# A change to a kernel

A Trainium2 kernel in raw Bass. Each change is traced through the code before it is run; then its result is given, and at the end why.

## The inputs

From the reference program:

~~~python
D_MODEL = 1024
BATCH = 1
SEQ = 256
DEPTH = 2
DEC_BATCH = 8
DEC_SEQ = 1
PAST_LEN = 1024
PAGE_SIZE = 128
N_ATTN_LAYERS = (DEPTH + 1) // 2
N_SSM_LAYERS = DEPTH // 2
RMS_EPS = 1e-6
MLA_HEADS = 16
QK_NOPE = 64
QK_ROPE = 32
V_DIM = 64
Q_RANK = 384
KV_RANK = 256
MLA_IN = Q_RANK + KV_RANK + QK_ROPE
ROPE_THETA = 10000.0
ATTN_SCALE = (QK_NOPE + QK_ROPE) ** -0.5
Q_BLOCK = 128
D_INNER = 2 * D_MODEL
SSM_HEAD_DIM = 64
SSM_HEADS = D_INNER // SSM_HEAD_DIM
SSM_GROUPS = 4
D_STATE = 128
CONV_W = 4
CONV_DIM = D_INNER + 2 * SSM_GROUPS * D_STATE
SSM_IN = D_INNER + CONV_DIM + SSM_HEADS
SSD_CHUNK = 128
DT_MIN = 0.001
DT_MAX = 0.1
D_FF = 2816
N_EXPERTS = 8
TOP_K = 2
D_FF_EXPERT = 2816
kernel_name = 'hybrid_mla_mamba2_moe_adaln_step'
F32 = jnp.float32
~~~

## The kernel

This version passes the check below. Parts that the changes do not touch are left out, as marked.

~~~python
from contextlib import ExitStack
import concourse.bass as bass
from concourse import mybir
F32 = mybir.dt.float32
I32 = mybir.dt.int32
ALU = mybir.AluOpType
ACT = mybir.ActivationFunctionType
AX = mybir.AxisListType.X
ds = bass.ds
P = 128
D = 1024
DC = D // P
TP = 256
NB = 8
T = TP + NB
TOKS = [(0, 128), (128, 128), (256, NB)]
EPS = 1e-6
H = 16
NOPE, ROPE, VD = 64, 32, 64
QK = NOPE + ROPE
QR, KVR = 384, 256
QC, KC = QR // P, KVR // P
SCALE = QK ** -0.5
PAST, PAGE = 1024, 128
NPG = PAST // PAGE
DI = 2048
IC = DI // P
SH, SP_, SG, SN = 32, 64, 4, 128
HG = SH // SG
# ... lines 30 to 33 left out
NE = 8
CAPH, CAPL = 128, 64
CAPS = CAPH + CAPL
ROUNDS = -(-T // CAPH)
NP = NE // 2
# ... lines 39 to 64 left out
    before = len(range(t % MS, MOE, NS)) if t % MS < NS else 0
# ... lines 66 to 68 left out
C_ID, C_ONE, C_U, C_UX, C_CAUSAL, C_IOTA = 0, 128, 256, 384, 512, 640
# ... lines 70 to 73 left out
C_SEL = C_TIE + NE
C_TOK = C_SEL + 9
C_ALL = C_TOK + 3
V_BADA, V_GMIX, V_GFFN = 0, 96, 112
# ... lines 78 to 83 stand in the diff
    return 16 * (n // NS + 1)
def ada1_pairs(h):
    return range(h * 12 // H, (h + 1) * 12 // H)
def build(nc, a, o):
    ctx = ExitStack()
    def sb(name, shape, dt=F32, c=None):
        return (c or ctx).enter_context(nc.sbuf_tensor(name, shape, dt))
    def sem(name):
        return ctx.enter_context(nc.semaphore(name))
    bank = [ctx.enter_context(nc.psum_tensor(f"bank{i}", [P, 512], F32)) for i in range(8)]
# ... lines 94 to 101 left out
    small = sb("small", [P, DC, NB])
    eps = sb("eps", [P, 2])
    ring = sb("ring", [P, NS, SLOT])
    ident = cst[:, C_ID:C_ID + P]
    ones = cst[:, C_ONE:C_ONE + P]
# ... lines 107 to 115 left out
    wkvb = sb("wkvb", [P, KC, 2 * D], c=c1)
    latcache = sb("latcache", [P, 4, NPG, KVR + ROPE], c=c1)
    wqb = latcache[:, 0:2, :, :].rearrange("p a b c -> p (a b c)")[:, 0:QC * H * QK].rearrange(
# ... lines 119 to 151 left out
    pages = sb("pages", [1, NB * NPG], I32, c=c1)
# ... lines 153 to 155 left out
    c2 = ExitStack()
    actT = sb("actT", [P, FC, T], c=c2)
# ... lines 158 to 163 stand in the diff
    convbuf = sb("convbuf", [P, 4 * (3 + T) + 2 * TP], c=c3)
    raw = convbuf[:, 0:4 * (3 + T)].rearrange("p (u t) -> p u t", u=4)
    acc = convbuf[:, 4 * (3 + T):].rearrange("p (u t) -> p u t", u=2)
    coff = convbuf[:, 0:8 * P].rearrange("p (u q t) -> p u q t", u=2, q=4)
    ecum = convbuf[:, 8 * P:12 * P].rearrange("p (q t) -> p q t", q=4)
    stT = sb("stT", [P, CVC, NB, 3], c=c3)
    usbuf = sb("usbuf", [P, CVC, 3 + 3 * NB], c=c3)
    usv = usbuf[:, :, :].rearrange("p c t -> p (c t)")
    tail = usv[:, 0:CVC * (3 + NB)].rearrange("p (c t) -> p c t", c=CVC)
    usy = usv[:, CVC * (3 + NB):CVC * (3 + 2 * NB)].rearrange("p (c t) -> p c t", c=CVC)
    ust = usv[:, CVC * (3 + 2 * NB):].rearrange("p (c t) -> p c t", c=CVC)
    btok = usv[:, 0:2 * P].rearrange("p (t n) -> p t n", t=2)
    cbT = usv[:, 2 * P:4 * P].rearrange("p (t n) -> p t n", t=2)
    dtbuf = sb("dtbuf", [P, 3, T], c=c3)
    dtw, dta, dtb = (dtbuf[:, i, :] for i in range(3))
    hin = dtbuf[:, :, :].rearrange("p i t -> p (i t)")[:, 0:512]
    dtT = sb("dtT", [P, T], c=c3)
# ... lines 181 to 187 stand in the diff
    segs = sb("segs", [P, 32 * P], c=c3)
# ... lines 189 to 195 stand in the diff
    st = sb("st", [P, 2, IC, SN], c=c3)
    wide = sb("wide", [P, 4 * T], c=c3)
    uout = wide[:, 0:8 * SN].rearrange("p (c n) -> p c n", c=8)
# ... lines 199 to 209 stand in the diff
    comb = sb("comb", [P, 3, NE], c=c4)
    slotix = sb("slotix", [P, 3, NE], c=c4)
    r1 = sb("r1", [P, 3], c=c4)
    r2 = sb("r2", [P, 3], c=c4)
    cnt = sb("cnt", [P, NE], c=c4)
# ... lines 215 to 238 left out
    yeH = sb("yeH", [P, D], c=c4)
    yeL = sb("yeL", [P, D], c=c4)
    ringx = sb("ringx", [P, MS - NS, SLOT], c=c4)
    hrow = nc.dram_tensor("hrow", [T, D], F32, kind="Internal").ap()
    hgrow = sb("hgrow", [P, 2, D], c=c4)
    rowix = [sb(f"rowix{i}", [P, 1], I32, c=c4) for i in range(2)]
# ... lines 245 to 258 stand in the diff
      heads_copied heads_turned lora_products lora_scalar lora_vector osamp_copied router_done start_in
      start_turned weights_ready zeroed""".split()
    s = {name: sem(name) for name in names}
    ring_ready = [sem(f"ring_ready{i}") for i in range(NS)]
# ... lines 263 to 269 stand in the diff
    wg0 = a["ffn_w_gate"][0].rearrange("(c p) n -> p c n", p=P)
    wu0 = a["ffn_w_up"][0].rearrange("(c p) n -> p c n", p=P)
# ... lines 272 to 299 left out
    def _(sp):
        def fill(slot, dst, src):
            sp.dma_start(dst, src).then_inc(ring_ready[slot], 16)
        def fill8(n, dst_cols, src, extra=0):
            sp.wait_ge(s["units"], extra * 2 + unit(n - NS))
            fill(n % NS, slot8(n)[:, 0:src.shape[1], 0:dst_cols], src)
        def ada(layer, base, first, last):
            for j in range(2 * (last - first)):
                n = base + j
                if n >= NS:
                    sp.wait_ge(s["units"], unit(n - NS))
                col = 512 * (first + j // 2)
                fill(n % NS, slot4(n), wada[layer, :, 4 * (j % 2):4 * (j % 2) + 4, col:col + 512])
        sp.dma_start(cn[0:1, :], a["c_prompt"]).then_inc(s["start_in"], 16)
        sp.dma_start(cn[1:9, :], a["c_sample"]).then_inc(s["start_in"], 16)
        sp.dma_start(cst[:], a["consts"]).then_inc(s["start_in"], 16)
        sp.dma_start(vn[0:96, 0, :], a["b_ada"].rearrange("l (r p) -> (l r) p", p=P)).then_inc(s["vecs_in"], 16)
        sp.dma_start(vn[96:112, 0, :], a["norm_mix_g"].rearrange("l (r p) -> (l r) p", p=P)).then_inc(s["vecs_in"], 16)
        sp.dma_start(vn[112:128, 0, :], a["norm_ffn_g"].rearrange("l (r p) -> (l r) p", p=P)).then_inc(s["vecs_in"], 16)
        sp.dma_start(vn[0:96, 1, :], a["ssm_conv_w"][0].rearrange("k (r p) -> (k r) p", p=P)).then_inc(s["vecs_in"], 16)
        sp.dma_start(vn[96:120, 1, :], a["ssm_conv_b"][0].rearrange("(r p) -> r p", p=P)).then_inc(s["vecs_in"], 16)
        sp.dma_start(vn[120:128, 1, :], a["norm_final_g"].rearrange("(r p) -> r p", p=P)).then_inc(s["vecs_in"], 16)
        sp.dma_start(vn[0:3, 2, :], a["mla_q_norm_g"][0].rearrange("(r p) -> r p", p=P)).then_inc(s["vecs_in"], 16)
        sp.dma_start(vn[3:5, 2, :], a["mla_kv_norm_g"][0].rearrange("(r p) -> r p", p=P)).then_inc(s["vecs_in"], 16)
        sp.dma_start(vn[5:21, 2, :], a["ssm_norm_g"][0].rearrange("(r p) -> r p", p=P)).then_inc(s["vecs_in"], 16)
        sp.dma_start(xn[:, 0:2, :], a["x_prompt"][0].rearrange("(c p) d -> p c d", p=P)).then_inc(s["x_in"], 16)
        sp.dma_start(xn[0:NB, 2, :], a["x_sample"].rearrange("b s d -> (b s) d")).then_inc(s["x_in"], 16)
        ada(0, ADA0, 0, 4)
        for j, w in enumerate((256, 256, 160)):
            fill8(IN0 + j, w, win0[:, :, 256 * j:256 * j + w])
        ada(0, ADAR, 4, 12)
# ... lines 331 to 337 stand in the diff
            load_pages(sp, b, lat_of(b), rope_of(b))
        sp.wait_ge(s["olat_group"], 2)
        with sp.Fori(0, 2) as i:
            for j in range(4):
                for w, src in enumerate((wg0, wu0)):
                    fill8(GU + 2 * j + w, 256, src[:, :, ds(i * 1024 + 256 * j, 256)], i * NS)
        for j in range(8, 11):
            for w, src in enumerate((wg0, wu0)):
# ... lines 346 to 355 left out
        for j in range(8):
            n = WOUT + j
            sp.wait_ge(s["units"], unit(n - NS))
            fill(n % NS, ring[:, n % NS, :].rearrange("p (c n) -> p c n", c=IC), wout_d[:, :, P * j:P * (j + 1)])
        sp.wait_ge(s["router_done"], 4)
        rounds = sp.value_load(rnd[0:1, 0:1], min_val=1, max_val=ROUNDS)
        with sp.Fori(0, rounds) as r:
            for p in range(NP):
                expert = {"heavy": sp.value_load(ids[0:1, p:p + 1], min_val=0, max_val=NE - 1),
                          "light": sp.value_load(ids[0:1, NP + p:NP + p + 1], min_val=0, max_val=NE - 1)}
                for tile in MOE_TILES[p * (MT // NP):(p + 1) * (MT // NP)]:
                    _, who, kind, g, i = tile
# ... lines 368 to 372 left out
                    else:
                        rows = SLOT // width
                        src = (mg if kind == "gate" else mu)[ds(e, 1), :, rows * i:rows * (i + 1), f0:f0 + width]
                    sp.wait_ge(s["moe_used"], r * MT + (t + 1))
                    sp.dma_start(moe_slot(t).rearrange("p (c n) -> p c n", c=rows),
                                 src.rearrange("a p c n -> (a p) c n")).then_inc(moe_ready[t % MS], 16)
    @block.gpsimd
# ... lines 380 to 395 stand in the diff
                g.wait_ge(s["ada_turned"], 24)
            if b == 0:
# ... lines 398 to 406 left out
                g.dma_start(o[5][0].rearrange("b s r -> (b s) r"), ltok[0:NB, 2, KVR:]).then_inc(s["out_done"], 16)
        g.wait_ge(s["out_done"], 64)
# ... lines 409 to 437 stand in the diff
        g.wait_ge(s["rows_out"], 48)
        g.wait_ge(s["router_done"], 4)
# ... lines 440 to 449 left out
        for t in range(2):
            g.wait_ge(s["yout_scalar"], t + 1)
            g.wait_ge(s["rows_copied"], DC + 6 + t + 1)
            g.dma_start(o[0][0, t * P:(t + 1) * P, :], yout[:, t, :]).then_inc(s["out_done"], 16)
        g.wait_ge(s["yout_scalar"], 3)
        g.wait_ge(s["rows_copied"], DC + 9)
# ... lines 456 to 458 left out
    def _(pe):
        mm = pe.matmul
        def tile_ready(n, more=0):
            pe.wait_ge(ring_ready[n % NS], more + ready_value(n))
        def square_sum(k, c):
            pe.wait_ge(s["sq_ready"], k * DC + c + 1)
            mm(bank[SQUARES[k]][:, 0:T], ones, squares(k, c), start=c == 0, stop=c == DC - 1).then_inc(s["ss_ready"], 1)
# ... lines 466 to 472 left out
        pe.wait_ge(s["vecs_in"], 144)
# ... lines 474 to 492 left out
        def ada_turn(u, out, copied):
            pe.wait_ge(s["ada_copied"], copied)
            for q in range(4):
                m = mm(out[q], adaS[:, u, q * P:(q + 1) * P], cst[:, C_SEL:C_SEL + 9], start=True, stop=True)
            m.then_inc(s["ada_turned"], 1)
        for c in range(DC):
            square_sum(0, c)
        pe.wait_ge(s["cond_silu"], 1)
# ... lines 501 to 524 left out
        for b_, c_, n_ in ((6, QC, KC), (5, 0, QC)):
            for k in range(n_):
# ... lines 527 to 533 stand in the diff
            for k in range(KC):
# ... lines 535 to 538 left out
        for t, (t0, tn) in enumerate(TOKS):
# ... lines 540 to 634 left out
        for g_ in range(2):
# ... lines 636 to 762 left out
        for c in (DC - 2, DC - 1):
# ... lines 764 to 770 stand in the diff
                m = pe.transpose(bank[4 + n][:, 24 * c:24 * c + 24], stn[:, cc * P:(cc + 1) * P], ident[0:24, 0:24])
# ... lines 772 to 774 left out
        for k in range(DC):
            m = mm(bank[6][0:SH, 0:T], slot8(DTW)[:, k, 0:SH], hT[:, k, :], start=k == 0, stop=k == DC - 1)
# ... lines 777 to 798 left out
        pe.wait_ge(s["us_silu"], 1)
        for n in range(2):
# ... lines 801 to 804 left out
            m.then_inc(s["heads_turned"], 1)
        pe.wait_ge(s["weights_ready"], 2)
        W17 = 2 * NB + 1
        for h in range(SH):
            m = mm(bank[7][(h % 2) * 64:(h % 2) * 64 + 64, W17 * (h // 2):W17 * (h // 2 + 1)], ident[0:SH, h:h + 1].to_broadcast([SH, 64]),
                   exr[0:SH, :], start=True, stop=True)
        m.then_inc(s["heads_turned"], 1)
# ... lines 812 to 826 stand in the diff
                if t == 0 and g_ > 0:
                    pe.wait_ge(s["y_ready"], 2 * g_)
                for q in range(4):
# ... lines 830 to 836 stand in the diff
            for t in range(2):
                m = mm(bank[7][:, (2 + t) * P:(3 + t) * P], bcT[:, g_, t * P:(t + 1) * P], bcT[:, SG + g_, t * P:(t + 1) * P], start=True, stop=True)
# ... lines 839 to 853 left out
            mm(bank[7][:, :], btok[:, 0, :], xdt[:, 2, :], start=True, stop=True).then_inc(s["hin_done"], 1)
            pe.wait_ge(s["hin_copied"], g_ + 1)
# ... lines 856 to 859 left out
            m.then_inc(s["hlast_done"], 1)
            for half in range(2):
                pe.wait_ge(s["seg_ready"], 4 * g_ + 2 * half + 2)
                pe.wait_ge(s["coff_ready"], 2 * g_ + half + 1)
                b_ = bank[4 + half]
                for q in range(4):
# ... lines 866 to 869 left out
                    mm(b_[rows, c0_:c0_ + P], xdt[:, 0, x0], gseg[:, half, 0, q, :], start=True, stop=True, skip_group_check=True)
# ... lines 871 to 889 stand in the diff
                m = mm(bank[4 + t][0:tn, 0:NE], hT[:, k, t0:t0 + tn], wr[:, k, :], start=k == 0, stop=k == DC - 1)
# ... lines 891 to 893 left out
        for n in range(6):
            t, half = n // 2, n % 2
            tn = TOKS[t][1]
            if n >= 4:
                pe.wait_ge(s["rows_copied"], DC + n - 3)
# ... lines 899 to 901 left out
            m.then_inc(s["rows_turned"], 1)
# ... lines 903 to 913 left out
        pe.wait_ge(s["rows_copied"], DC + 6)
# ... lines 915 to 1043 left out
        for n in range(6):
# ... lines 1045 to 1052 left out
            m.then_inc(s["rows_turned"], 1)
    @block.scalar
    def _(act):
        f = act.activation
        def square(k, c):
            if k == 1 and c >= QC + KC:
                act.wait_ge(s["ss_ready"], k * DC + c - (QC + KC) + 1)
            f(squares(k, c), xT[:, c, :], ACT.Square).then_inc(s["sq_ready"], 1)
        def deviation(k):
            act.wait_ge(s["ss_ready"], (k + 1) * DC)
            f(rvar[:], bank[SQUARES[k]][:, 0:T], ACT.Sqrt, scale=1.0 / D, bias=eps[:, 0:1]).then_inc(s["std_ready"], 1)
        def shift_in(k, layer, shift):
            for c in range(DC):
                act.wait_ge(s["h_scaled"], k * (DC + 1) + c + 2)
                f(hT[:, c, 0:TP], hT[:, c, 0:TP], ACT.Identity, bias=mod[:, layer, shift * DC + c, 0:1]).then_inc(s["h_ready"], 1)
# ... lines 1068 to 1073 stand in the diff
                    act.wait_ge(s["rows_copied"], c + 1)
                square(k, c)
# ... lines 1076 to 1079 left out
        f(scT[:, :, 0:9], bank[4][:, 0:9 * DC].rearrange("p (c n) -> p c n", c=DC), ACT.Silu).then_inc(s["cond_silu"], 1)
        norm_act(0, 0, 0)
        for m in range(6):
            act.wait_ge(s["units"], unit(IN0 + m // 2, m % 2))
            if m < 5:
                f(projT[:, m, :], bank[m % 4][:, 0:T], ACT.Copy).then_inc(s["in0_copied"], 1)
            else:
                f(krT[64:96, 0, :], bank[m % 4][64:96, 0:T], ACT.Copy).then_inc(s["in0_copied"], 1)
        act.wait_ge(s["in0_copied"], 6)
        f(hT[:, 0:5, :], projT[:], ACT.Square).then_inc(s["lora_scalar"], 1)
        for i, (b_, width) in enumerate(((6, KVR), (5, QR))):
            act.wait_ge(s["lora_products"], 2 + i)
            f(hT[:, b_, :], bank[b_][:, 0:T], ACT.Sqrt, scale=1.0 / width, bias=eps[:, 0:1]).then_inc(s["lora_scalar"], 1)
        for n in range(4):
            act.wait_ge(s["v_done"], n + 1)
            f(vtok[:, n // 2, 512 * (n % 2):512 * (n % 2 + 1)], bank[n][:], ACT.Copy).then_inc(s["v_copied"], 1)
        for h in range(H):
            act.wait_ge(s["q_done"], h + 1)
            f(qT[0:QK, h, :], bank[h % 2][0:QK, 0:T], ACT.Copy).then_inc(s["q_copied"], 1)
            act.wait_ge(s["k_done"], h + 1)
            f(kT[0:NOPE, h, :], bank[2][64 * (h % 2):64 * (h % 2) + NOPE, 0:TP], ACT.Copy).then_inc(s["k_copied"], 1)
# ... lines 1101 to 1103 left out
            f(wkT[:, h % 2, :], bank[6][0:NOPE, 0:KVR], ACT.Copy).then_inc(s["wk_copied"], 1)
# ... lines 1105 to 1120 left out
        for g_ in range(2):
            for j in range(4):
# ... lines 1123 to 1128 left out
                for n in range(4):
                    c, half, i = n // 2, n % 2, 4 * b + n
                    act.wait_ge(s["lat_turned"], i + 1)
                    f(latT[:, b % 2, c, 512 * half:512 * (half + 1)], bank[4 + i % 2][:], ACT.Copy).then_inc(s["lat_copied"], 1)
# ... lines 1133 to 1137 left out
            f(sampP[:, PAST:PAST + NB], s8[:], ACT.Exp, bias=nm1[:], scale=SCALE, accum_out=ssum3[:, 2:3]).then_inc(s["samp_exp"], 1)
# ... lines 1139 to 1153 left out
        for c in range(CVC):
# ... lines 1155 to 1159 left out
            f(raw[:, c % 4, 3:3 + T], bank[c % 4][:, 0:T], ACT.Copy).then_inc(s["conv_copied"], 1)
# ... lines 1161 to 1163 left out
        def z_act(n0, n1):
            for n in range(n0, n1):
# ... lines 1166 to 1172 stand in the diff
        f(dtT[0:SH, :], dta[0:SH, :], ACT.Ln).then_inc(s["dt_scalar"], 1)
        z_act(0, 2)
        act.wait_ge(s["weights_ready"], 1)
        f(feat[0:SH, 2:5, :], feat[0:SH, 2:5, :], ACT.Exp).then_inc(s["feat_exp"], 1)
        z_act(2, 4)
        act.wait_ge(s["us_ready"], 1)
        f(xcT[:, :, TP:T], usy[:, 0:IC, :], ACT.Silu)
        f(bcT[:, :, TP:T], usy[:, IC:CVC, :], ACT.Silu).then_inc(s["us_silu"], 1)
        act.wait_ge(s["heads_copied"], 3)
        f(expd[:, :, NB:2 * NB], expd[:, :, NB:2 * NB], ACT.Exp).then_inc(s["us_silu"], 1)
        for g_ in range(SG):
            for n in range(4 * g_, 4 * g_ + 4):
# ... lines 1185 to 1188 left out
                if n % 2:
                    if n > 1:
                        act.wait_ge(s["coff_ready"], n // 2)
                    f(ecum, bank[6][:].rearrange("p (q t) -> p q t", q=4), ACT.Exp).then_inc(s["ecum_exp"], 1)
            act.wait_ge(s["hin_done"], g_ + 1)
            f(hin, bank[7][:], ACT.Copy).then_inc(s["hin_copied"], 1)
            act.wait_ge(s["hlast_done"], g_ + 1)
            if g_:
                act.wait_ge(s["hlast_out"], 16 * g_)
            f(hout, bank[7][:].rearrange("p (q n) -> p q n", q=4), ACT.Copy).then_inc(s["hlast_copied"], 1)
            act.wait_ge(s["hlast_copied"], g_ + 1)
            act.dma_start(o[6][0, 0, HG * g_:HG * (g_ + 1)].rearrange("(q j) p n -> (j p) q n", j=2), hout).then_inc(s["hlast_out"], 16)
            z_act(*Z_BEHIND[g_])
            act.wait_ge(s["zy_ready"], g_ + 1)
# ... lines 1203 to 1213 stand in the diff
        f(eps[:, 1:2], eps[:, 0:1], ACT.Exp)
        act.wait_ge(s["router_done"], 1)
        f(prob[:], rt[0][:], ACT.Exp).then_inc(s["rt_exp"], 1)
        for n in range(6):
            t, half = n // 2, n % 2
            tn = TOKS[t][1]
            act.wait_ge(s["rows_turned"], DC + n + 1)
            f(htok[0:tn, t, 512 * half:512 * (half + 1)], bank[n % 4][0:tn, :], ACT.Copy).then_inc(s["rows_copied"], 1)
        act.wait_ge(s["router_done"], 4)
        rounds = act.value_load(rnd[0:1, 0:1], min_val=1, max_val=ROUNDS)
        def gathered(n):
            for i in range(4):
                act.wait_ge(s["gathered"], n * 4 + (i + 1))
                f(hg[:, 2 * i:2 * i + 2, :], bank[i % 2][:, 0:2 * CAPS].rearrange("p (j t) -> p j t", j=2), ACT.Copy).then_inc(s["hg_ready"], 1)
        with act.Fori(0, rounds) as r:
            for p in range(NP):
# ... lines 1230 to 1232 left out
                for g, (_, width) in enumerate(GROUPS):
# ... lines 1234 to 1240 left out
                    f(turnH[:, 0:width // P, :], bank[3][:, 0:width].rearrange("p (q t) -> p q t", t=P), ACT.Copy).then_inc(s["moe_copied"], 1)
                act.wait_ge(s["moe_used"], r * MT + moe_done(p, "heavy", "down", NG - 1))
                for half in range(2):
                    f(yeH[:, 512 * half:512 * (half + 1)], bank[4 + half][:], ACT.Copy).then_inc(s["ye_ready"], 1)
                act.wait_ge(s["moe_used"], r * MT + moe_done(p, "light", "down", NG - 1))
                for half in range(2):
                    f(yeL[:, 512 * half:512 * (half + 1)], bank[6 + half][:], ACT.Copy).then_inc(s["ye_ready"], 1)
# ... lines 1248 to 1257 left out
    def _(v):
        steps = [0]
        def link(ins):
            steps[0] += 1
            ins.then_inc(s["dve_step"], 1)
            v.wait_ge(s["dve_step"], steps[0])
# ... lines 1264 to 1298 left out
        v.tensor_copy(vec[:], bank[5][:, 0:V_ALL]).then_inc(s["ada_copied"], 2)
        for c in range(DC):
            v.wait_ge(s["rows_turned"], c + 1)
            v.tensor_copy(xT[:, c, :], bank[c % 4][:, 0:T]).then_inc(s["rows_copied"], 1)
# ... lines 1303 to 1308 left out
            v.tensor_copy(adaS[:, q % 2, :], bank[4 + q % 2][:]).then_inc(s["ada_copied"], 1)
# ... lines 1310 to 1312 left out
        for i, (b_, c0_, c1_) in enumerate(((6, QC, QC + KC), (5, 0, QC))):
            v.wait_ge(s["lora_scalar"], 2 + i)
            link(v.reciprocal(hT[:, b_, :], hT[:, b_, :]))
            for c in range(c0_, c1_):
                ins = v.scalar_tensor_tensor(out=projT[:, c, :], in0=projT[:, c, :], scalar=vec[:, V_QG + c:V_QG + c + 1],
# ... lines 1318 to 1339 left out
                v.tensor_copy(adaS[:, (h // 2) % 2, :], bank[3][:]).then_inc(s["ada_copied"], 1)
# ... lines 1341 to 1365 left out
                v.tensor_copy(adaS[:, p % 2, :], bank[3 + 4 * (p % 2)][:]).then_inc(s["ada_copied"], 1)
# ... lines 1367 to 1374 left out
        for g_ in range(2):
# ... lines 1376 to 1393 left out
            for n in range(3):
                v.wait_ge(s["samp_pt_turned"], 3 * g_ + n + 1)
                if n < 2:
                    ins = v.tensor_copy(sampPT[:, 4 * n:4 * n + 4, :], bank[4 + n][:].rearrange("p (q t) -> p q t", q=4))
                else:
                    ins = v.tensor_copy(sampPT[0:NB, NPG, :], bank[6][0:NB, 0:P])
                ins.then_inc(s["samp_pt_copied"], 1)
# ... lines 1401 to 1410 left out
        with v.Fori(0, FC // 2) as j:
            for q in range(2):
                v.wait_ge(s["gate_silu"], j * 2 + (q + 1))
                v.wait_ge(s["units"], j * 4 + unit(GU + 1, q))
                v.tensor_tensor(actT[:, ds(j * 2 + q, 1), :], sgate[:, q:q + 1, :], bank[2 + q][:, 0:T].unsqueeze(1), ALU.mult).then_inc(s["act_ready"], 1)
# ... lines 1416 to 1433 left out
            v.scalar_tensor_tensor(out=a_, in0=r_[:, 3:3 + TP], scalar=w[3], in1=a_, op0=ALU.mult, op1=ALU.add).then_inc(s["conv_summed"], 1)
        v.wait_ge(s["conv_summed"], CVC)
# ... lines 1436 to 1442 stand in the diff
        v.wait_ge(s["dt_scalar"], 1)
        v.tensor_scalar(A, B_, 1.0, None, ALU.add).then_inc(s["dt_vector"], 1)
# ... lines 1445 to 1461 left out
        v.tensor_scalar(feat[0:SH, 3, :], feat[0:SH, 2, :], e1, None, ALU.add).then_inc(s["weights_ready"], 1)
        v.tensor_copy(exr[0:SH, 0:NB], L[:, TP:T])
        v.tensor_copy(exr[0:SH, NB:2 * NB], X[:, TP:T])
        v.tensor_copy(exr[0:SH, 2 * NB:], hp_[0:SH, 2:3]).then_inc(s["weights_ready"], 1)
# ... lines 1466 to 1468 left out
        v.tensor_tensor(feat[0:SH, 4, :], feat[0:SH, 4, :], feat[0:SH, 1, :], ALU.mult).then_inc(s["weights_ready"], 1)
# ... lines 1470 to 1476 left out
            v.wait_ge(s["tail_turned"], n + 1)
            v.tensor_copy(cvtok[0:3 + NB, 512 * n:512 * (n + 1)], bank[4 + n % 2][0:3 + NB, :]).then_inc(s["tail_copied"], 1)
# ... lines 1479 to 1513 stand in the diff
            if hv == 0:
# ... lines 1515 to 1520 stand in the diff
            for t in range(2):
                v.wait_ge(s["xt_turned"], 2 * g_ + t + 1)
                src = bank[4 + t][:].rearrange("p (h x) -> p h x", h=HG)
                for slot, kind in (((0, 0), (2, 2), (3, 3)) if t == 0 else ((1, 1), (4, 4))):
                    ins = v.tensor_tensor(xdt[:, slot, :].rearrange("p (h x) -> p h x", h=HG), src,
                                          bc(wtok[:, kind, HG * g_:HG * (g_ + 1)], [P, HG, SP_]), ALU.mult)
            ins.then_inc(s["xdt_ready"], 1)
# ... lines 1528 to 1531 left out
            def seg(n):
# ... lines 1533 to 1536 left out
                for q in range(4):
                    hh = HG * g_ + 4 * half + q
                    ins = v.tensor_scalar(dseg[:, n % 2, q, :], bank[6][:, q * P:(q + 1) * P], wtok[:, 5 + t, hh:hh + 1], 0.0,
                                          ALU.subtract, ALU.min)
                ins.then_inc(s["seg_min"], 1)
            def weigh(n):
# ... lines 1543 to 1545 left out
                if t:
                    v.wait_ge(s["ecum_exp"], n // 2 + 1)
                    v.tensor_tensor(coff[:, half], ecum, mid(bcT[:, SG + g_, P:TP], 4), ALU.mult).then_inc(s["coff_ready"], 1)
# ... lines 1549 to 1564 stand in the diff
                    c = 4 * g_ + 2 * half + q
                    ins = v.scalar_tensor_tensor(out=xcT[:, c, 0:TP], in0=xcT[:, c, 0:TP], scalar=expd[:, c, 2 * NB:2 * NB + 1],
                                                 in1=bank[4 + half][:, q * TP:(q + 1) * TP], op0=ALU.mult, op1=ALU.add)
# ... lines 1568 to 1594 stand in the diff
        v.memset(sgL[:], 0.0).then_inc(s["moe_act"], 1)
# ... lines 1596 to 1600 left out
        for t, (_, tn) in enumerate(TOKS):
            ins = v.tensor_copy(rt[1][0:tn, t, :], bank[4 + t][0:tn, 0:NE])
# ... lines 1603 to 1617 left out
        link(v.scalar_tensor_tensor(out=rt[2][:], in0=rt[1][:], scalar=-2.0, in1=prob[:], op0=ALU.mult, op1=ALU.add))
# ... lines 1619 to 1629 left out
        link(v.scalar_tensor_tensor(out=keys[:], in0=bank[7][:, 3 * NE:4 * NE], scalar=float(NE), in1=cst[:, C_TIE:C_TIE + NE],
                                    op0=ALU.mult, op1=ALU.add))
# ... lines 1632 to 1646 left out
        for rows, t0, t1 in ((P, 0, 2), (NB, 2, 3)):
            ins = v.tensor_scalar(slotix[0:rows, t0:t1, :], slotix[0:rows, t0:t1, :], -1.0, None, ALU.add)
# ... lines 1649 to 1654 left out
        def picks(p):
            for t, (t0, tn) in enumerate(TOKS):
                v.tensor_scalar(pick[0:tn, t, 0:CAPH], iota[0:tn], slots[0:tn, t, p:p + 1], None, ALU.is_equal)
                ins = v.tensor_scalar(pick[0:tn, t, CAPH:CAPS], iota[0:tn, 0:CAPL], slots[0:tn, t, NP + p:NP + p + 1], None, ALU.is_equal)
            ins.then_inc(s["pick_ready"], 1)
        def weighted(p):
            for t, (t0, tn) in enumerate(TOKS):
                v.tensor_scalar(pickw[0:tn, t, 0:P], iota[0:tn], slots[0:tn, t, p:p + 1], combs[0:tn, t, p:p + 1], ALU.is_equal, ALU.mult)
                ins = v.tensor_scalar(pickw[0:tn, t, P:2 * P], iota2[0:tn], slots[0:tn, t, NP + p:NP + p + 1],
# ... lines 1664 to 1715 left out
            v.tensor_copy(yout[0:tn, t, 512:1024], bank[(3 + t) % 4][0:tn, :]).then_inc(s["rows_copied"], 1)
# ... lines 1717 to 1761 left out
~~~

## The check

Each version is built for the chip and then run in the instruction-level simulator with its race detector on. The run must end, and the outputs must be finite and agree with the reference within bounds. A version can fail by a data race, a semaphore race, a deadlock, NaN or inf, wrong values, a read of memory that it has not written, or a refusal by the build. The simulator fills memory that was never written with NaN and refuses most reads of bytes that still belong to an earlier tile.

## Change 1, to the kernel above

~~~diff
--- before.py
+++ after.py
@@ -78,6 +78,7 @@
 V_CW, V_CB, V_GFIN = 128, 224, 248
 V_QG, V_KVG, V_SNG = 256, 259, 261
 V_ALL = 277
+RENEW = [NB - 2, NB - 1] + list(range(NB - 2))
 def unit(n, q=1):
     return 2 * n + q + 1
 def ready_value(n):
@@ -158,6 +159,7 @@
     sgate = sb("sgate", [P, 2, T], c=c2)
     c2.close()
     c3 = ExitStack()
+    wr = sb("wr", [P, DC, NE], c=c3)
     xcT = sb("xcT", [P, IC, T], c=c3)
     bcT = sb("bcT", [P, 2 * SG, T], c=c3)
     sz = sb("sz", [P, IC, T], c=c3)
@@ -181,7 +183,8 @@
     dtA = sb("dtA", [P, T], c=c3)
     hp_ = sb("hp_", [P, 4], c=c3)
     feat = sb("feat", [P, 7, P], c=c3)
-    wtok = sb("wtok", [P, 7, SH], c=c3)
+    wtok = sb("wtok", [P, 8, SH], c=c3)
+    bcdot = wtok[:, 7, :].rearrange("p (g b) -> p g b", g=SG)
     exr = sb("exr", [P, 2 * NB + 1], c=c3)
     expd = sb("expd", [P, IC, 2 * NB + 1], c=c3)
     xdt = sb("xdt", [P, 5, 512], c=c3)
@@ -189,7 +192,6 @@
     dseg = segs[:, 0:8 * P].rearrange("p (u q t) -> p u q t", u=2, q=4)
     eseg = segs[:, 8 * P:16 * P].rearrange("p (u q t) -> p u q t", u=2, q=4)
     gseg = segs[:, 16 * P:32 * P].rearrange("p (u v q t) -> p u v q t", u=2, v=2, q=4)
-    outn = segs[:, 0:2 * T].rearrange("p (u t) -> p u t", u=2)
     cvtok = segs[0:3 + NB, 0:CVC * P]
     hout = stT[:, :, :, :].rearrange("p c b k -> p (c b k)")[:, 0:4 * P].rearrange("p (q n) -> p q n", q=4)
     bctok = sb("bctok", [NB, D], c=c3)
@@ -199,11 +201,17 @@
     ysT = sb("ysT", [P, IC, NB], c=c3)
     xds = sb("xds", [P, IC, NB], c=c3)
     stn = sz[:, :, :].rearrange("p c t -> p (c t)")[0:3 * NB, 0:CVC * P]
-    sqi = wide[:, :].rearrange("p (c t) -> p c t", c=4)
+    sqi = [z.rearrange("p (c t) -> p c t", c=4) for z in (wide[:, :], segs[:, 16 * P:16 * P + 4 * T])]
+    outn = segs[:, 16 * P + 4 * T:16 * P + 6 * T].rearrange("p (u t) -> p u t", u=2)
+    xbc = usv[:, 4 * P:5 * P].rearrange("p (c b) -> p c b", c=IC)
+    xflat = xcT[:, :, :].rearrange("p c t -> p (c t)")
+    renewed = [z.rearrange("p (c n) -> p c n", c=IC) for z in (xflat[:, 0:IC * SN], xflat[:, IC * SN:2 * IC * SN], segs[:, 0:IC * SN])]
+    brow = [xdt[:, i, :] for i in range(5)] + [convbuf[:, 512 * i:512 * (i + 1)] for i in range(3)]
+    bcd = nc.dram_tensor("bcd", [NB, D], F32, kind="Internal").ap()
     c3.close()
     c4 = ExitStack()
+    sb("wr_kept", [P, DC, NE], c=c4)
     htok = sb("htok", [P, 3, D], c=c4)
-    wr = sb("wr", [P, DC, NE], c=c4)
     prob = sb("prob", [P, 3, NE], c=c4)
     rt = [sb(f"rt{i}", [P, 3, NE], c=c4) for i in range(4)]
     msk = sb("msk", [P, 3, NE], c=c4)
@@ -245,14 +253,14 @@
     index_log = nc.dram_tensor("index_log", [ROUNDS * NP, 1], I32, kind="Internal").ap()
     yout = sb("yout", [P, 3, D], c=c4)
     c4.close()
-    names = """vecs_in x_in wmla_in pages_in ssm_in wr_in cond_silu rows_turned rows_copied ada_added ada_copied ada_turned x_ready
+    names = """vecs_in x_in pool_in cond_silu rows_turned rows_copied ada_added ada_copied ada_turned x_ready
       sq_ready ss_ready std_ready h_scaled h_ready x_final yout_scalar in0_copied ltok_turned ltok_copied v_done v_copied
       q_done q_copied k_done k_copied wk_turned wk_copied q_rotated q_ready qlat_done s_done s_maxed s_exp p_ready
       pt_turned pt_copied o_done o_copied lat_turned lat_copied rope_turned rope_copied samp_scored samp_maxed
       samp_exp samp_p_ready samp_pt_turned samp_pt_copied olat_group os_done wo_added gate_silu act_ready down_added
       stn_turned stn_copied conv_copied conv_summed conv_silu us_ready us_silu tail_turned tail_copied feat_exp
       xt_turned xdt_ready btok_copied cb_done cb_ready cum_spread seg_min seg_exp seg_ready ecum_exp
-      coff_ready hin_done hin_copied y_done y_ready hlast_done hlast_copied hlast_out bc_spread st_ready ys_ready
+      coff_ready hin_done hin_copied y_done y_ready hlast_done hlast_copied hlast_out c_spread rows_spread outer_ready st_ready ys_ready
       z_silu zy_ready gsq_ready gss_ready wout_added logit_done rt_exp rank_done pick_ready
       gathered index_done index_ready rows_out rows_gathered hg_ready back_turned back_ready ye_ready scat_done scat_added moe_used
       moe_silu moe_act moe_turned moe_copied out_done dve_step units dt_scalar dt_vector gated_vector gained
@@ -263,7 +271,7 @@
     moe_ready = ring_ready + [sem(f"moe_ready{i}") for i in range(NS, MS)]
     lat_ready = [sem(f"lat_ready{i}") for i in range(NB)]
     st_loaded = [sem(f"st_loaded{i}") for i in range(2)]
-    st_stored = [sem(f"st_stored{i}") for i in range(2)]
+    st_stored = [sem(f"st_stored{i}") for i in range(3)]
     wada = a["w_ada"].rearrange("l (c p) n -> l p c n", p=P)
     win0 = a["mla_w_in"][0].rearrange("(c p) n -> p c n", p=P)
     wo_d = a["mla_w_o"][0].rearrange("(c p) n -> p c n", p=P)
@@ -331,7 +339,7 @@
         ada(1, ADA1, 0, 12)
         for j in range(4):
             fill8(WO + j, 256, wo_d[:, :, 256 * j:256 * (j + 1)])
-        sp.wait_ge(s["pages_in"], 16)
+        sp.wait_ge(s["pool_in"], 16)
         sp.wait_ge(s["units"], unit(GU + 3 - NS))
         sp.wait_ge(s["ada_turned"], 24)
         for b in (4, 5):
@@ -380,16 +388,16 @@
     def _(g):
         g.memset(eps[:], EPS)
         g.memset(scT[:], 0.0).then_inc(s["zeroed"], 1)
-        g.dma_start(pages[:], a["page_table"].rearrange("b n -> (b n)").rearrange("(a n) -> a n", a=1)).then_inc(s["pages_in"], 16)
+        g.dma_start(pages[:], a["page_table"].rearrange("b n -> (b n)").rearrange("(a n) -> a n", a=1)).then_inc(s["pool_in"], 16)
         g.wait_ge(s["start_turned"], 1)
         g.wait_ge(s["start_turned"], 2)
         g.wait_ge(s["rows_turned"], DC)
         g.wait_ge(s["units"], unit(ADA0 + 7))
-        g.dma_start(wkvb[:], a["mla_w_kvb"][0].rearrange("(c p) n -> p c n", p=P)).then_inc(s["wmla_in"], 16)
-        g.dma_start(wqb, a["mla_w_qb"][0].rearrange("(c p) n -> p c n", p=P)).then_inc(s["wmla_in"], 16)
+        g.wait_ge(s["pool_in"], 16)
+        g.dma_start(wkvb[:], a["mla_w_kvb"][0].rearrange("(c p) n -> p c n", p=P)).then_inc(s["pool_in"], 16)
+        g.dma_start(wqb, a["mla_w_qb"][0].rearrange("(c p) n -> p c n", p=P)).then_inc(s["pool_in"], 16)
         g.memset(qpeT[0:ROPE, :, H:32], 0.0).then_inc(s["zeroed"], 1)
         g.memset(qlatT[:, :, :, H:32], 0.0).then_inc(s["zeroed"], 1)
-        g.wait_ge(s["pages_in"], 16)
         for b in (0, 1, 2, 3, 6, 7):
             if b == 6:
                 g.wait_ge(s["units"], unit(GU + 3 - NS))
@@ -409,29 +417,37 @@
         g.wait_ge(s["down_added"], DC)
         g.memset(raw[:, :, 0:3], 0.0).then_inc(s["zeroed"], 1)
         for i, name in enumerate(("ssm_dt_bias", "ssm_a_log", "ssm_d")):
-            g.dma_start(hp_[0:SH, i:i + 1], a[name][0].rearrange("(h a) -> h a", a=1)).then_inc(s["ssm_in"], 16)
-        g.dma_start(stn, a["state_conv"][0].rearrange("b k n -> (b k) n")).then_inc(s["ssm_in"], 16)
+            g.dma_start(hp_[0:SH, i:i + 1], a[name][0].rearrange("(h a) -> h a", a=1)).then_inc(s["pool_in"], 16)
+        g.dma_start(stn, a["state_conv"][0].rearrange("b k n -> (b k) n")).then_inc(s["pool_in"], 16)
         sview = a["state_ssm"][0].rearrange("b (c j) p n -> b (j p) c n", j=2)
         oview = o[8][0].rearrange("b (c j) p n -> b (j p) c n", j=2)
         for b in range(2):
             g.dma_start(st[:, b], sview[b]).then_inc(st_loaded[b], 16)
+        g.dma_start(wr[:], a["moe_w_router"][0].rearrange("(c p) n -> p c n", p=P)).then_inc(s["pool_in"], 16)
         g.dma_start(o[9][0][:, 0:2, :], a["state_conv"][0][:, 1:3, :]).then_inc(s["out_done"], 16)
         g.wait_ge(s["tail_copied"], 6)
         g.dma_start(o[7][0, 0], cvtok[0:3, :]).then_inc(s["out_done"], 16)
         g.dma_start(o[9][0][:, 2, :], cvtok[3:3 + NB, :]).then_inc(s["out_done"], 16)
-        for b in range(NB):
-            g.wait_ge(s["st_ready"], 2 * b + 2)
-            g.dma_start(oview[b], st[:, b % 2]).then_inc(st_stored[b % 2], 16)
-            if b + 2 < NB:
-                g.wait_ge(st_stored[b % 2], 16 * (b // 2 + 1))
-                g.wait_ge(s["ys_ready"], b + 1)
-                g.dma_start(st[:, b % 2], sview[b + 2]).then_inc(st_loaded[b % 2], 16)
-        g.wait_ge(st_stored[0], 64)
-        g.wait_ge(st_stored[1], 64)
+        g.wait_ge(s["heads_copied"], 2)
+        g.dma_start(bcd, bctok[:]).then_inc(s["rows_spread"], 16)
+        for b in range(2, NB):
+            g.wait_ge(s["ys_ready"], b - 1)
+            g.dma_start(st[:, b % 2], sview[b]).then_inc(st_loaded[b % 2], 16)
+        g.wait_ge(s["rows_spread"], 16)
+        g.wait_ge(s["y_done"], 2 * SG)
+        for i, b in enumerate(RENEW):
+            g.dma_start(brow[i], bcd[b:b + 1, 0:512].to_broadcast([P, 512])).then_inc(s["rows_spread"], 16)
+        for i, b in enumerate(RENEW):
+            g.wait_ge(s["st_ready"], i + 1)
+            g.dma_start(oview[b], renewed[(i + 2) % 3]).then_inc(st_stored[(i + 2) % 3], 16)
+            if i < NB - 2:
+                g.dma_start(st[:, i % 2], sview[i]).then_inc(st_loaded[i % 2], 16)
+        g.wait_ge(st_stored[0], 48)
+        g.wait_ge(st_stored[1], 32)
+        g.wait_ge(st_stored[2], 48)
         g.wait_ge(s["hlast_out"], 64)
         g.wait_ge(s["out_done"], 112)
         g.wait_ge(s["wout_added"], DC)
-        g.dma_start(wr[:], a["moe_w_router"][0].rearrange("(c p) n -> p c n", p=P)).then_inc(s["wr_in"], 16)
         for t, (t0, tn) in enumerate(TOKS):
             g.wait_ge(s["rows_copied"], DC + 2 * t + 2)
             g.dma_start(hrow[t0:t0 + tn, :], htok[0:tn, t, :]).then_inc(s["rows_out"], 16)
@@ -527,7 +543,7 @@
                 m = mm(bank[b_][:, 0:T], ones, hT[:, c_ + k, :], start=k == 0, stop=k == n_ - 1)
             m.then_inc(s["lora_products"], 1)
         pe.wait_ge(s["lora_vector"], 1)
-        pe.wait_ge(s["wmla_in"], 32)
+        pe.wait_ge(s["pool_in"], 48)
         wv = wkvb[:, :, :].rearrange("p c (h x) -> p c h x", h=H)
         for n in range(4):
             t, half = n // 2, n % 2
@@ -764,7 +780,7 @@
             square_sum(2, c)
         keep_clock(bank[6], 3)
         linear(XBC, CVC, DC, hT, "conv_copied", 0, 4, h_from=2 * DC)
-        pe.wait_ge(s["ssm_in"], 64)
+        pe.wait_ge(s["pool_in"], 112)
         for n in range(2):
             for c in range(12):
                 cc = 12 * n + c
@@ -812,15 +828,16 @@
         pe.wait_ge(s["weights_ready"], 3)
         for i in range(7):
             m = pe.transpose(bank[6][:, SH * i:SH * (i + 1)], feat[0:SH, i, :], ident[0:SH, 0:SH])
-        m.then_inc(s["heads_turned"], 1)
+        pe.wait_ge(s["weights_ready"], 4)
+        mm(bank[6][:, 7 * SH:8 * SH], ones, small[:, 0:SG, :].rearrange("p g b -> p (g b)"), start=True, stop=True).then_inc(s["heads_turned"], 1)
         pe.wait_ge(s["heads_copied"], 2)
         pe.wait_ge(s["heads_copied"], 4)
         def spread(b):
-            pe.wait_ge(s["ys_ready"], b) if b else pe.wait_ge(s["heads_copied"], 3)
-            for n in range(2):
-                m = mm(bank[2 + n][:, :], ident[0:NB, b:b + 1].to_broadcast([NB, P]), bctok[:, 512 * n:512 * (n + 1)], start=True, stop=True)
-            m.then_inc(s["bc_spread"], 1)
+            if b >= 2:
+                pe.wait_ge(s["ys_ready"], b - 1)
+            mm(bank[2 + b % 2][:, :], ident[0:NB, b:b + 1].to_broadcast([NB, P]), bctok[:, 512:1024], start=True, stop=True).then_inc(s["c_spread"], 1)
         spread(0)
+        spread(1)
         cumsp = 0
         for g_ in range(SG):
             for t in range(2):
@@ -830,7 +847,6 @@
                     m = pe.transpose(bank[4 + t][:, q * P:(q + 1) * P], xcT[:, 4 * g_ + q, t * P:(t + 1) * P], ident)
                 m.then_inc(s["xt_turned"], 1)
             if g_ > 0:
-                spread(2 * g_)
                 pe.wait_ge(s["hlast_copied"], g_)
             for t in range(2):
                 pe.transpose(bank[7][:, t * P:(t + 1) * P], bcT[:, g_, t * P:(t + 1) * P], ident)
@@ -871,19 +887,22 @@
                     mm(b_[rows, c0_ + P:c0_ + TP], xdt[:, 1, x0], gseg[:, half, 1, q, :], start=True, stop=False, skip_group_check=True)
                     m = mm(b_[rows, c0_ + P:c0_ + TP], hin[:, x0], coff[:, half, q, :], start=False, stop=True, skip_group_check=True)
                 m.then_inc(s["y_done"], 1)
-            spread(2 * g_ + 1)
+            if g_ < SG - 1:
+                spread(2 * g_ + 2)
             z_chunks(*Z_BEHIND[g_])
+            if g_ < SG - 1:
+                spread(2 * g_ + 3)
         pe.wait_ge(s["gated_vector"], 1)
         pe.wait_ge(s["gained"], SG)
         linear(WOUT, DC, IC, sz, "wout_added", 0, 2)
         for n in range(4):
             pe.wait_ge(s["gsq_ready"], n + 1)
             for k in range(4):
-                m = mm(bank[7][:, 0:T], ones, sqi[:, k, :], start=n == 0 and k == 0, stop=n == 3 and k == 3)
+                m = mm(bank[7][:, 0:T], ones, sqi[n % 2][:, k, :], start=n == 0 and k == 0, stop=n == 3 and k == 3)
             m.then_inc(s["gss_ready"], 1)
         linear(WOUT, DC, IC, sz, "wout_added", 2, norm=3, lag=2)
         keep_clock(bank[6], 3)
-        pe.wait_ge(s["wr_in"], 16)
+        pe.wait_ge(s["pool_in"], 128)
         for k in range(DC):
             pe.wait_ge(s["h_ready"], 3 * DC + k + 1)
             for t, (t0, tn) in enumerate(TOKS):
@@ -1068,6 +1087,8 @@
         def norm_act(k, layer, shift):
             f(eps[:, 1:2], eps[:, 0:1], ACT.Sqrt)
             for c in range(DC):
+                if k == 3 and c + 1 < NB:
+                    outer(c + 1)
                 if k:
                     act.wait_ge(s["x_ready"], (k - 1) * DC + c + 1)
                 else:
@@ -1166,7 +1187,7 @@
                 act.wait_ge(s["units"], unit(ZW + n // 2, n % 2))
                 f(sz[:, n, :], bank[n % 2][:, 0:T], ACT.Silu).then_inc(s["z_silu"], 1)
         act.wait_ge(s["dt_vector"], 1)
-        act.wait_ge(s["ssm_in"], 64)
+        act.wait_ge(s["pool_in"], 112)
         f(dtb[0:SH, :], dta[0:SH, :], ACT.Exp)
         f(hp_[0:SH, 3:4], hp_[0:SH, 1:2], ACT.Exp).then_inc(s["dt_scalar"], 1)
         act.wait_ge(s["dt_vector"], 2)
@@ -1203,11 +1224,24 @@
             for c in range(4 * g_, 4 * g_ + 4):
                 ins = f(sz[:, c, 0:TP], xcT[:, c, 0:TP], ACT.Copy, scale=vec[:, V_SNG + c:V_SNG + c + 1])
             ins.then_inc(s["gained"], 1)
+        def outer(i):
+            if i == 0:
+                act.wait_ge(s["rows_spread"], 16 + 16 * NB)
+            if i == 1:
+                act.wait_ge(s["gated_vector"], 1)
+            if i >= 3:
+                act.wait_ge(st_stored[(i + 2) % 3], 16 * (i // 3))
+            b = RENEW[i]
+            for c in range(IC):
+                ins = f(renewed[(i + 2) % 3][:, c, :], brow[i][:, SN * (c // 4):SN * (c // 4 + 1)], ACT.Copy, scale=xds[:, c, b:b + 1])
+            ins.then_inc(s["outer_ready"], 1)
+        act.wait_ge(s["zy_ready"], SG + 1)
         for n in range(4):
-            act.wait_ge(s["zy_ready"], SG + 1)
-            if n:
-                act.wait_ge(s["gss_ready"], n)
-            f(sqi, xcT[:, 4 * n:4 * n + 4, :], ACT.Square).then_inc(s["gsq_ready"], 1)
+            if n >= 2:
+                act.wait_ge(s["gss_ready"], n - 1)
+            f(sqi[n % 2], xcT[:, 4 * n:4 * n + 4, :], ACT.Square).then_inc(s["gsq_ready"], 1)
+            if n == 1:
+                outer(0)
         act.wait_ge(s["gss_ready"], 4)
         f(rvar[:], bank[7][:, 0:T], ACT.Sqrt, scale=1.0 / DI, bias=eps[:, 0:1]).then_inc(s["gsq_ready"], 1)
         norm_act(3, 1, 3)
@@ -1436,7 +1470,7 @@
         link(v.tensor_copy(small[:, 0, :], tail[:, 0, 3:]))
         W, A, B_, L, X = (z[0:SH, :] for z in (dtw, dta, dtb, dtT, dtA))
         v.wait_ge(s["units"], unit(DTW))
-        v.wait_ge(s["ssm_in"], 64)
+        v.wait_ge(s["pool_in"], 112)
         link(v.tensor_scalar(W, bank[6][0:SH, 0:T], hp_[0:SH, 0:1], None, ALU.add))
         link(v.tensor_scalar(A, W, -1.0, None, ALU.mult))
         v.tensor_tensor(A, A, W, ALU.min).then_inc(s["dt_vector"], 1)
@@ -1479,35 +1513,23 @@
         for n in range(2):
             v.wait_ge(s["heads_turned"], n + 1)
             v.tensor_copy(bctok[:, 512 * n:512 * (n + 1)], bank[4 + n][0:NB, :]).then_inc(s["heads_copied"], 1)
+        v.wait_ge(s["us_silu"], 1)
+        v.tensor_tensor(small[:, 0:SG, :], bcT[:, 0:SG, TP:T], bcT[:, SG:2 * SG, TP:T], ALU.mult).then_inc(s["weights_ready"], 1)
         v.wait_ge(s["heads_turned"], 3)
         v.tensor_copy(expd[:], bank[7][:, 0:IC * (2 * NB + 1)].rearrange("p (c n) -> p c n", c=IC)).then_inc(s["heads_copied"], 1)
         v.wait_ge(s["heads_turned"], 4)
-        v.tensor_copy(wtok[:], bank[6][:, 0:7 * SH].rearrange("p (i h) -> p i h", i=7)).then_inc(s["heads_copied"], 1)
+        v.tensor_copy(wtok[:], bank[6][:, 0:8 * SH].rearrange("p (i h) -> p i h", i=8)).then_inc(s["heads_copied"], 1)
         v.wait_ge(s["heads_copied"], 4)
-        v.wait_ge(s["us_silu"], 1)
         v.wait_ge(s["us_silu"], 2)
         link(v.tensor_tensor(xds[:], xcT[:, :, TP:T], expd[:, :, 0:NB], ALU.mult))
         v.wait_ge(s["conv_silu"], CVC)
         v.wait_ge(s["out_done"], 112)
-        def state_update(b, hv):
+        def state_output(b, hv):
             if hv == 0:
-                v.wait_ge(s["bc_spread"], b + 1)
+                v.wait_ge(s["c_spread"], b + 1)
                 v.wait_ge(st_loaded[b % 2], 16 * (b // 2 + 1))
-                if b:
-                    v.wait_ge(s["ys_ready"], b)
             shape = [P, 2, SG, SN]
-            b_row = bank[2][:].rearrange("p (g n) -> p g n", g=SG)[:, 2 * hv:2 * hv + 2, :].unsqueeze(2).to_broadcast(shape)
-            xb = xds[:, 8 * hv:8 * hv + 8, b].rearrange("p (g h) -> p g h", g=2).unsqueeze(3).to_broadcast(shape)
-            link(v.tensor_tensor(uout.rearrange("p (g h) n -> p g h n", g=2), b_row, xb, ALU.mult))
-            state = st[:, b % 2, 8 * hv:8 * hv + 8, :]
-            for c in range(8):
-                decay = expd[:, 8 * hv + c, NB + b:NB + b + 1]
-                ins = v.scalar_tensor_tensor(out=state[:, c, :], in0=state[:, c, :], scalar=decay, in1=uout[:, c, :], op0=ALU.mult, op1=ALU.add)
-            ins.then_inc(s["st_ready"], 1)
-        def state_output(b, hv):
-            v.wait_ge(s["st_ready"], 2 * b + hv + 1)
-            shape = [P, 2, SG, SN]
-            c_row = bank[3][:].rearrange("p (g n) -> p g n", g=SG)[:, 2 * hv:2 * hv + 2, :].unsqueeze(2).to_broadcast(shape)
+            c_row = bank[2 + b % 2][:].rearrange("p (g n) -> p g n", g=SG)[:, 2 * hv:2 * hv + 2, :].unsqueeze(2).to_broadcast(shape)
             state = st[:, b % 2, 8 * hv:8 * hv + 8, :].rearrange("p (g h) n -> p g h n", g=2)
             link(v.tensor_tensor(uout.rearrange("p (g h) n -> p g h n", g=2), state, c_row, ALU.mult))
             ins = v.tensor_reduce(ysT[:, 8 * hv:8 * hv + 8, b:b + 1], uout, AX, ALU.add)
@@ -1515,6 +1537,16 @@
                 link(ins)
             else:
                 ins.then_inc(s["ys_ready"], 1)
+                v.wait_ge(s["ys_ready"], b + 1)
+        def state_renew(i):
+            v.wait_ge(s["outer_ready"], i + 1)
+            if i >= 2:
+                v.wait_ge(st_loaded[i % 2], 16 * ((i + 6) // 2 + 1))
+            out = renewed[(i + 2) % 3]
+            for c in range(IC):
+                ins = v.scalar_tensor_tensor(out=out[:, c, :], in0=st[:, i % 2, c, :], scalar=expd[:, c, NB + RENEW[i]:NB + RENEW[i] + 1],
+                                             in1=out[:, c, :], op0=ALU.mult, op1=ALU.add)
+            ins.then_inc(s["st_ready"], 1)
         def group(g_):
             if g_:
                 v.wait_ge(s["y_done"], 2 * g_)
@@ -1549,16 +1581,15 @@
             n0 = 4 * g_
             seg(n0)
             seg(n0 + 1)
-            state_update(2 * g_, 0)
+            state_output(2 * g_, 0)
             weigh(n0)
             seg(n0 + 2)
-            state_output(2 * g_, 0)
             weigh(n0 + 1)
             seg(n0 + 3)
-            state_update(2 * g_, 1)
+            state_output(2 * g_, 1)
             weigh(n0 + 2)
             weigh(n0 + 3)
-            state_output(2 * g_, 1)
+            state_output(2 * g_ + 1, 0)
             for half in range(2):
                 v.wait_ge(s["y_done"], 2 * g_ + half + 1)
                 for q in range(2):
@@ -1568,27 +1599,35 @@
                 ins.then_inc(s["y_ready"], 1)
         for g_ in range(SG):
             group(g_)
-            for hv in range(2):
-                state_update(2 * g_ + 1, hv)
-                state_output(2 * g_ + 1, hv)
+            state_output(2 * g_ + 1, 1)
             v.wait_ge(s["y_ready"], 2 * g_ + 2)
             v.wait_ge(s["z_silu"], 4 * g_ + 4)
             v.tensor_tensor(xcT[:, 4 * g_:4 * g_ + 4, 0:TP], xcT[:, 4 * g_:4 * g_ + 4, 0:TP], sz[:, 4 * g_:4 * g_ + 4, 0:TP],
                             ALU.mult).then_inc(s["zy_ready"], 1)
         v.wait_ge(s["ys_ready"], NB)
+        v.tensor_tensor(xbc.rearrange("p (g q) b -> p g q b", g=SG), xds[:].rearrange("p (g q) b -> p g q b", g=SG),
+                        bcdot.unsqueeze(2).to_broadcast([P, SG, 4, NB]), ALU.mult)
+        link(v.tensor_tensor(ysT[:], ysT[:], expd[:, :, NB:2 * NB], ALU.mult))
         link(v.tensor_tensor(xcT[:, :, TP:T], xcT[:, :, TP:T], bc(expd[:, :, 2 * NB], [P, IC, NB]), ALU.mult))
+        link(v.tensor_tensor(ysT[:], ysT[:], xbc, ALU.add))
         link(v.tensor_tensor(xcT[:, :, TP:T], xcT[:, :, TP:T], ysT[:], ALU.add))
         v.tensor_tensor(xcT[:, :, TP:T], xcT[:, :, TP:T], sz[:, :, TP:T], ALU.mult).then_inc(s["zy_ready"], 1)
         v.wait_ge(s["zy_ready"], SG + 1)
         v.tensor_tensor(sz[:, :, TP:T], xcT[:, :, TP:T], bc(vec[:, V_SNG:V_SNG + IC], [P, IC, NB]), ALU.mult).then_inc(s["gated_vector"], 1)
+        state_renew(0)
         v.wait_ge(s["gss_ready"], 4)
         v.wait_ge(s["gsq_ready"], 5)
         link(v.reciprocal(rstd[:], rvar[:]))
         for c in range(DC):
+            if c + 1 < DC:
+                state_renew(c + 1)
             v.wait_ge(s["units"], unit(WOUT + c))
             link(v.tensor_tensor(outn[:, c % 2, :], bank[c % 4][:, 0:T], rstd[:], ALU.mult))
             residual(c, outn[:, c % 2, :], 1, 2, "wout_added")
         norm(3, 1, 3, 4, V_GFFN + DC)
+        v.wait_ge(st_stored[0], 48)
+        v.wait_ge(st_stored[1], 32)
+        v.wait_ge(st_stored[2], 48)
         v.memset(turnH[:, 0, 0:NB], 0.0).then_inc(s["scat_added"], 1)
         v.memset(turnH[:, 1, 0:NB], 0.0).then_inc(s["x_final"], DC)
         v.memset(sgH[:], 0.0).then_inc(s["moe_act"], 1)
~~~

### Trace

1. Hunks, in order.
 - `RENEW` = [6,7,0,1,2,3,4,5].
 - `wr` moves to the head of c3, with `wr_kept` in c4. `wtok` gains plane 7 (`bcdot`).
 - `outn`, two `sqi`, `xbc`, three `renewed`, eight `brow` are views of `segs`, `wide`, `usv`, `xcT`, `xdt`, `convbuf`. `bcd` is new DRAM.
 - `pages_in`, `wmla_in`, `ssm_in` and `wr_in` become `pool_in`. `c_spread`, `rows_spread` and `outer_ready` are added, and `st_stored` has three entries.
 - SP waits `pool_in` 16. GpSimd gets new load, store and broadcast loops.
 - PE waits `pool_in` 48, 112, 128. It gains a ones product into bank 6, and one-bank spreads into banks 2 and 3.
 - ACT gains `outer` and alternates `sqi`. DVE drops `state_update` and gains `state_renew`, a B·C product and an `xbc` term.

2. Views. `segs` has 4096 columns: `renewed[2]` 0..2047, `sqi[1]` 2048..3135 (4*272=1088 with T=TP+NB=264 giving 1056, so in fact 2048..3103), `outn` next 528, to 3631. `xcT` has 16*264=4224 columns, and `renewed[0:2]` take 4096. `convbuf` has 4*267+512=1580 against 1536 for three rows. `usv` has 24*27=648, and `xbc` takes 512..639. All fit.

3. Can `brow` overwrite live `xdt`, `coff` or `ecum`? The broadcasts follow `g.wait_ge(s["y_done"], 2 * SG)`. The eighth `y_done` comes from the last product reading `xdt`, `hin` and `coff`; earlier PE products complete in order. `ecum` is read by DVE before `coff_ready`, which those products need. `eseg` and `dseg` are consumed before `seg_ready`. This closes.

4. Can `renewed[0]` and `[1]` destroy `xcT` too soon? They are first written by `outer(2)` (slot 1) and `outer(1)` (slot 0). `outer(1)` waits `gated_vector` 1, the last DVE read of `xcT`. The squares precede it on ACT, which waits `gss_ready` 4 in between. `gained` copies are also earlier on ACT, ahead of that wait. `outer(0)` writes `segs` only. This closes.

5. State loads. The loads for b=2..7 wait `ys_ready` b-1, so sample b-2 is finished: b=2 waits 1, b=5 waits 4, b=7 waits 6. DVE waits 16*(b//2+1), for b=7 64. Slots then hold samples 6 and 7, as `RENEW[0:2]` wants. Renew i=2 waits 16*5=80: four loads plus the reload of `sview[0]`, issued after `st_ready` 1. Renew 7 waits 16*7=112: loads 1,3,5,7 and reloads i=1,3,5 give 112. Each reload follows the DVE use of the previous one, so these waits see no early increments.

6. Stores. Slot 2 takes i=0,3,6 (48), slot 0 takes 1,4,7 (48), slot 1 takes 2,5 (32). `outer(3)` waits `st_stored[2]` 16, `outer(7)` waits `st_stored[0]` 32. A same-slot later store needs the later `outer`, so no two are in flight together. The final waits match.

7. Is there a cycle between `outer`, `state_renew` and `residual`? ACT runs `outer(c+1)` before square c. DVE runs `state_renew(c+1)` before residual c. Square c-1 needs residual c-1, which precedes renew c+1 on DVE. For c=0, `outer(1)` needs only `gated_vector`, already issued. `outer(0)` needs `rows_spread` 144 = 16+128, of which the 128 are issued after `y_done` 8. No cycle.

8. Spreads. Bank 2+b%2: spread b waits `ys_ready` b-1, so b=2 needs sample 0 done, which `state_output(2 * g_, 1)` gives within group 0. Spread 3 waits `ys_ready` 2, supplied after group 0 and before group 1. The last is spread 7, at g_=2. DVE reads the other bank meanwhile. The ones product goes to bank 6 columns 224..255 after `weights_ready` 4, and `wtok` is copied after its completion. The value is B·C per group, as the new output term needs.

9. Now `pool_in`, early part. Pages bring 16. `g.wait_ge(s["pool_in"], 16)` stands before `wkvb` and `wqb`, so 16 means pages landed; 48 means all three. The next DMAs follow `g.wait_ge(s["down_added"], DC)`, long after the product phase that PE enters through its 48 wait. Those two waits are sound.

10. `pool_in`, later part. From 48, three `hp_` DMAs and `stn` bring 64, so 112 is the full count of those. Then two `st` loads go out on other semaphores, and directly `g.dma_start(wr[:], ...).then_inc(s["pool_in"], 16)`. Which line holds `wr` until 112 is reached? Between the `hp_` loop and the `wr` DMA the printed hunk has only the `stn` DMA, the `sview` and `oview` names and `g.dma_start(st[:, b], sview[b])`; none waits.

11. Do the waits for 112 run before `wr` can count? PE has `pe.wait_ge(s["pool_in"], 112)` before transposing `stn`; ACT has it before reading `hp_`; DVE has it before `hp_[0:SH, 0:1]`. None orders GpSimd's `wr` issue. Five DMAs may be in flight, worth 80 toward 64. One case: three `hp_` (96) and `wr` (112) have landed while `stn`, 24 rows of 12 KiB, has not. The wait passes and PE reads `stn` during its write. Partial engine increments mix likewise.

12. Does queue order rescue it? The Trainium skill, "DMA: Bandwidth & Descriptors", says nothing orders DMAs across the 16 engines, and that two DMAs in flight sharing a semaphore can satisfy a wait before the earlier has fully landed. Being on one Pool queue is therefore no cover. In the old code `ssm_in` had exactly 64 and `wr_in` was separate.

13. Other merged or shared counts: `rows_spread` 16 is waited on before the eight broadcasts; `out_done` 112 is a full total; `pool_in` 128 is a full total. `wr` lands at the head of c3 after `down_added`, and `wr_kept` holds those bytes in c4.

14. Weighing: layout, state rotation, spreads and stores close. The open place is the wait for `pool_in` 112, reachable by increments of `wr` in place of `stn` or `hp_`. It is a structural ambiguity, present on every schedule that a detector examines, and is met before the router phase. The data race on `stn` is its consequence. The forecast is a semaphore race.

Verdict before the run: it fails with a semaphore race (chance of passing: 10 in 100).

### Result

The version failed with a semaphore race.

~~~text
SemaphoreRace: PE (I-4981) waits for semaphore $102 pool_in >= 112, which can be met by Pool (I-2589) (incremented it to 64), Pool (I-2590) (incremented it to 80), Pool (I-2591) (incremented it to 96), Pool (I-2592) (incremented it to 112) and also by Pool (I-2590) (incremented it to 80), Pool (I-2591) (incremented it to 96), Pool (I-2592) (incremented it to 112), Pool (I-2595) (incremented it to 128): on hardware the wait may pass after either.
~~~

## Trying a fix

Steps 10 and 11 found this: I-2590 to I-2592 are likely the last two hp_ loads and stn, and I-2595 the wr load, whose 16 can replace the 16 of I-2589 in the PE wait for 112. GpSimd has to see 112 before it issues wr.

~~~diff
--- before.py
+++ after.py
@@ -424,4 +424,5 @@
         for b in range(2):
             g.dma_start(st[:, b], sview[b]).then_inc(st_loaded[b], 16)
+        g.wait_ge(s["pool_in"], 112)
         g.dma_start(wr[:], a["moe_w_router"][0].rearrange("(c p) n -> p c n", p=P)).then_inc(s["pool_in"], 16)
         g.dma_start(o[9][0][:, 0:2, :], a["state_conv"][0][:, 1:3, :]).then_inc(s["out_done"], 16)
~~~

The wr increment now comes after all four increments counted by the waits for 112 on PE, ACT and DVE, so it cannot stand in for one. The total stays 128, and no semaphore or space is added. The new wait needs only DMAs already issued, so it adds no cycle. What remains is a second fault hidden by the first, in the reused views or left-out lines, which keeps some doubt. Chance of passing: 86 in 100.

The patched version failed with a data race.

~~~text
RaceCondition: Single-core race (core 0)
WRITE(ringx) without proper synchronization with prior op READ(stT) that updates hlast_out to 64, but this WRITE only waited on hlast_out >= 48. Both are SDMA packets (numbered per (queue, engine) ring, over the whole run, in the order their producers registered them): prior is packets on HWDGE queue of Activation (qActDynamicHW) engines 0,1,2,3,4,5,6,7,8,9,10,11,12,13,14,15 (#3 on engine 0); current is packets on HWDGE queue of SP (qSPDynamicHW) engines 0,1,2,3,4,5,6,7,8,9,10,11,12,13,14,15 (#176 on engine 0): different DMA queues, and nothing but a waited semaphore orders packets across queu [cut]
[cut]
~~~

### A second try, on top of the first

The first fault is gone; another that it hid now shows. WRITE(ringx) is a load on the SP queue. READ(stT) is the fourth state store from hout, which views stT, on the Activation queue; it brings hlast_out to 64. ACT itself waits for at most 16 * 3 = 48. In the old code GpSimd waited for 64 before it loaded wr, and PE waited for wr_in, so router_done 4, for which SP waits before its MoE loads, came after that read. Change 1 moved the wr load ahead of that wait and cut the chain. DVE gained waits for st_stored and already had out_done 112, but has none for hlast_out 64. The wait belongs beside the three for st_stored, before DVE's router work, so that SP inherits it through router_done.

~~~diff
--- before.py
+++ after.py
@@ -1627,4 +1627,5 @@
             residual(c, outn[:, c % 2, :], 1, 2, "wout_added")
         norm(3, 1, 3, 4, V_GFFN + DC)
+        v.wait_ge(s["hlast_out"], 64)
         v.wait_ge(st_stored[0], 48)
         v.wait_ge(st_stored[1], 32)
~~~

DVE passes hlast_out 64 before its first printed c4 write and its router work, so the SP loads into ringx follow the last read of stT through router_done. The value 64 is the full total of four stores, issued by ACT before the squares, so no cycle arises. The other drains that the old wr load carried, out_done 112 and st_stored, already stand on DVE. A further lost ordering in left-out lines is the main risk. Chance of passing: 86 in 100.

The patched version passed the check.

The run confirms both waits together; the patched version was not run on a chip. The first wait cures the shared count, as the second run's different message shows, and the second cures the race on `stT`. Given up is the overlap of the `wr` load with `stn` and `hp_`; the `o[9]` copy behind it waits too. That `router_done` carries DVE's wait to SP rests on left-out lines, which the try did not say. The first try's "has to" is too strong: waits for 128, the full total with `wr`, in place of those for 112 would also leave no other set of increments that can meet them.

## Why change 1 failed

A threshold on a shared semaphore proves that given loads landed only if no other set of increments can reach it; the DMA page of the Trainium skill and the first message both rest on this. Before the change, `ssm_in` counted just these four loads, and `wr` had `wr_in` and was issued after `wout_added`. A chip could be harmed: the page reports stale reads after such waits, so `stn` or `hp_` might be read before they land.

The second fault has its own rule: a wait that stands before a load may also order a later reuse of other bytes, through the engines that wait for that load, and moving the load ahead of the wait cuts that order. `g.wait_ge(s["hlast_out"], 64)` had protected `stT` through the late `wr` load. Nothing but a waited semaphore orders DMAs of different queues, so SP's load into `ringx` might overwrite `hout` before the last store has read it.

The trace in hindsight. The forecast of a semaphore race was right, and steps 10 and 11 decided it. The trace's example leaves out `stn`, while the message leaves out I-2589, likely an `hp_` load; both are the same fault. Step 2 wrote 1088 and corrected itself to 1056. Step 3's claim that "`eseg` and `dseg` are consumed before `seg_ready`" leans partly on left-out lines. The first result says nothing of the closures of steps 3 to 8; the patched version keeps the lines they examine, so its run supports them. Step 13 saw where `wr` and `wr_kept` lie, but the trace never asked what the late `wr` load had ordered. The `hlast_out` stores were the gap, and the run after the first try showed it. Step 14's claim that layout and stores close was therefore too wide: the reuse of `stT` by `ringx` was open as well.

To carry over. When DMA semaphores are merged, add up at each wait every increment except those ordered after the wait or after all the increments it is meant to count: a threshold below that total does not show which loads landed, even when all come from one queue. When a load moves ahead of waits, check which later reuse of memory those waits had ordered.
